# Ordering of the vector and scalar engines' reads of the transposed-merge PSUM tiles, ahead of the seven-product output stage

A Trainium2 kernel in raw Bass, reviewed for correctness before it was run.

## The reference

~~~python
import math
import jax, jax.numpy as jnp
from jax import lax
import numpy as np
D_MODEL = 4096
BATCH = 1
SEQ = 256
DEPTH = 1
CHUNK = 64
Q_BLOCK = 128
HEAD_DIM = 128
ATTN_WIDTH = D_MODEL // 2
ATTN_HEADS = ATTN_WIDTH // HEAD_DIM
RNN_WIDTH = D_MODEL // 2
RNN_BLOCKS = 16
RNN_BLOCK_DIM = RNN_WIDTH // RNN_BLOCKS
CONV_W = 4
RG_C = 8.0
N_BRANCH = 2
EPS = 1e-6
IN_SPLITS = (ATTN_WIDTH, ATTN_WIDTH, ATTN_WIDTH, ATTN_WIDTH, ATTN_HEADS, RNN_WIDTH, RNN_WIDTH)
IN_COLS = sum(IN_SPLITS)
kernel_name = "hybrid_fox_rglru_gated_merge"
def _rms(xf, eps=EPS):
    return xf * lax.rsqrt(jnp.mean(jnp.square(xf), axis=-1, keepdims=True) + eps)
def _split_cols(p):
    idx = np.cumsum(IN_SPLITS)[:-1].tolist()
    return jnp.split(p, idx, axis=-1)
def _forgetting_attention(q, k, v, log_f):
    B, H, S, Dh = q.shape
    n_blocks = S // Q_BLOCK
    scale = 1.0 / math.sqrt(Dh)
    F = jnp.cumsum(log_f, axis=-1)
    k_pos = jnp.arange(S)
    def block(i):
        start = i * Q_BLOCK
        q_blk = lax.dynamic_slice_in_dim(q, start, Q_BLOCK, axis=2)
        F_q = lax.dynamic_slice_in_dim(F, start, Q_BLOCK, axis=2)
        s = jnp.einsum('bhqd,bhkd->bhqk', q_blk, k) * scale
        s = s + (F_q[..., :, None] - F[..., None, :])
        q_pos = start + jnp.arange(Q_BLOCK)
        mask = q_pos[:, None] >= k_pos[None, :]
        s = jnp.where(mask, s, jnp.float32(-1e30))
        p = jax.nn.softmax(s, axis=-1)
        return jnp.einsum('bhqk,bhkd->bhqd', p, v)
    out = lax.map(block, jnp.arange(n_blocks))
    out = jnp.transpose(out, (1, 2, 0, 3, 4)).reshape(B, H, S, Dh)
    return out
def _causal_depthwise_conv(x, w, b):
    S = x.shape[1]
    xp = jnp.pad(x, ((0, 0), (CONV_W - 1, 0), (0, 0)))
    out = b
    for tap in range(CONV_W):
        out = out + xp[:, tap:tap + S, :] * w[tap]
    return out
def _rg_lru(xr, w_rg_a, b_rg_a, w_rg_x, b_rg_x, lru_lambda):
    B, S, W = xr.shape
    xb = xr.reshape(B, S, RNN_BLOCKS, RNN_BLOCK_DIM)
    r = jax.nn.sigmoid(jnp.einsum('bsnd,nde->bsne', xb, w_rg_a).reshape(B, S, W) + b_rg_a)
    i = jax.nn.sigmoid(jnp.einsum('bsnd,nde->bsne', xb, w_rg_x).reshape(B, S, W) + b_rg_x)
    log_a = -RG_C * r * jax.nn.softplus(-lru_lambda)
    a = jnp.exp(log_a)
    mult = jnp.sqrt(-jnp.expm1(2.0 * log_a))
    bx = mult * (i * xr)
    def combine(left, right):
        a_l, b_l = left
        a_r, b_r = right
        return a_l * a_r, a_r * b_l + b_r
    _, h = lax.associative_scan(combine, (a, bx), axis=1)
    return h
def setup_inputs(seed: int = 0) -> dict:
    key = jax.random.key(seed)
    ks = jax.random.split(key, 24)
    D = D_MODEL
    f32 = jnp.float32
    nrm = lambda k, shape, s: jax.random.normal(k, shape, f32) * s
    x = nrm(ks[0], (BATCH, SEQ, D), 1.0)
    c = nrm(ks[1], (BATCH, D), 1.0)
    w_ada = nrm(ks[2], (D, 3 * D), 0.5 * D ** -0.5)
    b_ada = nrm(ks[3], (3 * D,), 0.02)
    norm_w = 1.0 + nrm(ks[4], (D,), 0.02)
    w_in = nrm(ks[5], (D, IN_COLS), D ** -0.5)
    b_f = 3.0 + nrm(ks[6], (ATTN_HEADS,), 0.5)
    q_norm_w = 1.0 + nrm(ks[7], (HEAD_DIM,), 0.02)
    k_norm_w = 1.0 + nrm(ks[8], (HEAD_DIM,), 0.02)
    conv_w = nrm(ks[9], (CONV_W, RNN_WIDTH), CONV_W ** -0.5)
    conv_b = nrm(ks[10], (RNN_WIDTH,), 0.02)
    w_rg_a = nrm(ks[11], (RNN_BLOCKS, RNN_BLOCK_DIM, RNN_BLOCK_DIM), RNN_BLOCK_DIM ** -0.5)
    b_rg_a = nrm(ks[12], (RNN_WIDTH,), 0.02)
    w_rg_x = nrm(ks[13], (RNN_BLOCKS, RNN_BLOCK_DIM, RNN_BLOCK_DIM), RNN_BLOCK_DIM ** -0.5)
    b_rg_x = nrm(ks[14], (RNN_WIDTH,), 0.02)
    a_base = jax.random.uniform(ks[15], (RNN_WIDTH,), f32, 0.9, 0.999)
    sig_l = a_base ** (1.0 / RG_C)
    lru_lambda = jnp.log(sig_l) - jnp.log1p(-sig_l)
    w_br_attn = nrm(ks[16], (ATTN_WIDTH, D), ATTN_WIDTH ** -0.5)
    w_br_rnn = nrm(ks[17], (RNN_WIDTH, D), RNN_WIDTH ** -0.5)
    w_gate = nrm(ks[18], (D, N_BRANCH * D), D ** -0.5)
    b_gate = nrm(ks[19], (N_BRANCH * D,), 0.02)
    w_out = nrm(ks[20], (D, D), D ** -0.5)
    return {"x": x, "c": c, "w_ada": w_ada, "b_ada": b_ada, "norm_w": norm_w,
            "w_in": w_in, "b_f": b_f, "q_norm_w": q_norm_w, "k_norm_w": k_norm_w,
            "conv_w": conv_w, "conv_b": conv_b, "w_rg_a": w_rg_a, "b_rg_a": b_rg_a,
            "w_rg_x": w_rg_x, "b_rg_x": b_rg_x, "lru_lambda": lru_lambda,
            "w_br_attn": w_br_attn, "w_br_rnn": w_br_rnn, "w_gate": w_gate,
            "b_gate": b_gate, "w_out": w_out}
def reference(x, c, w_ada, b_ada, norm_w, w_in, b_f, q_norm_w, k_norm_w, conv_w, conv_b,
              w_rg_a, b_rg_a, w_rg_x, b_rg_x, lru_lambda, w_br_attn, w_br_rnn, w_gate,
              b_gate, w_out):
    dt = x.dtype
    f32 = jnp.float32
    B, S, D = x.shape
    mod = jnp.dot(jax.nn.silu(c.astype(f32)), w_ada.astype(f32)) + b_ada.astype(f32)
    shift, scale, gate_res = jnp.split(mod, 3, axis=-1)
    for _layer in range(DEPTH):
        h = _rms(x.astype(f32)) * norm_w.astype(f32)
        h = (h * (1.0 + scale[:, None, :]) + shift[:, None, :]).astype(dt)
        proj = jnp.einsum('bsd,de->bse', h, w_in)
        q, k, v, z_a, f_logit, x_r, z_r = _split_cols(proj)
        def heads(t):
            return t.reshape(B, S, ATTN_HEADS, HEAD_DIM).transpose(0, 2, 1, 3).astype(f32)
        qh = _rms(heads(q)) * q_norm_w.astype(f32)
        kh = _rms(heads(k)) * k_norm_w.astype(f32)
        vh = heads(v)
        log_f = jax.nn.log_sigmoid(f_logit.astype(f32) + b_f.astype(f32))
        log_f = jnp.transpose(log_f, (0, 2, 1))
        att = _forgetting_attention(qh, kh, vh, log_f)
        att = att.transpose(0, 2, 1, 3).reshape(B, S, ATTN_WIDTH)
        y_a = (att * jax.nn.silu(z_a.astype(f32))).astype(dt)
        y_a = jnp.einsum('bsw,wd->bsd', y_a, w_br_attn)
        xc = _causal_depthwise_conv(x_r.astype(f32), conv_w.astype(f32), conv_b.astype(f32))
        hr = _rg_lru(xc, w_rg_a.astype(f32), b_rg_a.astype(f32), w_rg_x.astype(f32),
                     b_rg_x.astype(f32), lru_lambda.astype(f32))
        y_r = (hr * jax.nn.silu(z_r.astype(f32))).astype(dt)
        y_r = jnp.einsum('bsw,wd->bsd', y_r, w_br_rnn)
        g = jax.nn.sigmoid(jnp.einsum('bsd,de->bse', h, w_gate).astype(f32) + b_gate.astype(f32))
        g_a, g_r = jnp.split(g, N_BRANCH, axis=-1)
        merged = (g_a * y_a.astype(f32) + g_r * y_r.astype(f32)).astype(dt)
        out = jnp.einsum('bsd,de->bse', merged, w_out)
        x = (x.astype(f32) + gate_res[:, None, :] * out.astype(f32)).astype(dt)
    return x
_drawn_inputs = setup_inputs
def setup_inputs(seed=0):
    import zlib
    import numpy as np
    out = dict(_drawn_inputs(seed))
    spreads = {}
    factors = {'b_ada': 3.884,
     'norm_w': 8.0,
     'b_f': 6.715,
     'q_norm_w': 8.0,
     'k_norm_w': 8.0,
     'conv_b': 6.569,
     'w_rg_a': 2.871,
     'b_rg_a': 64.0,
     'b_rg_x': 41.322,
     'b_gate': 21.846}
    for name, (base, spread) in spreads.items():
        noise = np.random.default_rng([zlib.crc32(name.encode()), seed]).standard_normal(out[name].shape)
        drawn = base * np.exp(spread * noise) if base else spread * noise
        out[name] = __import__('jax').numpy.asarray(drawn.astype(out[name].dtype))
    for name, factor in factors.items():
        out[name] = (out[name] * factor).astype(out[name].dtype)
    return out
~~~

## The kernel before

This version failed with a data race:

~~~text
PsumBankConflict: PSUM bank conflict (core 0): DVE READ(ps_t) and the earlier Activation READ(ps_t) both use PSUM bank 4, partitions 0-31, and nothing orders them: the earlier instruction is Activation instruction #1389 and engine DVE is only synchronized with Activation instructions through #1388. Two engines may not access one 2048-byte PSUM bank within the same 32-partition quadrant at the same time, reads included and whether or not their bytes overlap (here partitions 0-127 on Activation and 0-127 on DVE): the bank is one single-ported RAM per partition and the hardware does not arbitrate. On trn2 the NEFF runs to completion and NRT reports TRAINIUM_NC_ERROR_TYPE_PSUM_COLLISION (NRT_EXEC_COMPLETED_WITH_ERR, code 1004), a colliding read can return corrupted data and a colliding Activation or DVE write is mostly dropped; measured for every pairing of a PE write, an Activation read or write and a DVE read or write in one block, clean across quadrants and across banks. Order the two with a semaphore wait, or put them on different banks. (neuron-cc's scheduler fences such pairs, in a pass concourse does not run; Tile serializes the accesses to each PSUM bank.)
Prior Instruction I-7505 : ACT Activation wait:S[mt_t]>=1 out=[dt.float32@comb0_88_set:[[512, 128], [1, 512]]] in=[dt.float32@ps_t_set:[[1024, 128], [1, 512]], 0, 1, 0] func=ActivationFunctionType.Copy  update:S[comb_in]++1
[cut]
~~~

Parts that the change does not touch are left out, as marked.

~~~python
from contextlib import ExitStack
import concourse.bass as bass
from concourse import mybir
F32 = mybir.dt.float32
F32R = mybir.dt.float32r
ALU = mybir.AluOpType
ACT = mybir.ActivationFunctionType
AX = mybir.AxisListType
P = 128
D = 4096
SEQ = 256
NT = SEQ // P
KT = D // P
HEADS = 16
WIDTH = HEADS * P
BLOCKS = WIDTH // P
TAPS = 4
EPS = 1e-6
CW = 512
UK = 2
BPJ = CW // P
LAND = 4
PARTS = 2
ACCS = 2
CH = D // CW
GU = D // (UK * P)
RU = WIDTH // (UK * P)
XR_COL = 4 * WIDTH + HEADS
K_BLK, V_BLK, ZA_BLK, XR_BLK, ZR_BLK = 16, 32, 48, 64, 80
SINGLES = 6
SIZES = [1] * SINGLES + [2] * ((D // (UK * P) - SINGLES) // 2)
GROUPS = len(SIZES)
FROM_UNIT = [sum(SIZES[:g]) for g in range(GROUPS + 1)]
GROUP_OF = [g for g, size in enumerate(SIZES) for _ in range(size)]
ADA_T = D // P
CHANNELS = UK * P
FIRST_TILES = ADA_T // 2
TILE_AT = [FIRST_TILES * (k - 1) for k in FROM_UNIT]
TILES = TILE_AT[GROUPS]
FIRST_ACC = 6, 7
BY_PE, JOINED = 3, 12
WARM = 28
RING = 3
EARLY_SLOT = 0, 1, 2, 8, 9, 10, 11, 12, 13, 14
EARLY = len(EARLY_SLOT)
LAST_REST = 4
ADA_PACE = (4, 5), (10, 11)
TURN_AT, SCALE_AT, LOW_AT, READY = (0, 3, 4), (0, 5, 5), (0, 6, 7), (0, 7, 9)
LOG1P_TERMS = 7
RES_TILES = ADA_T
RES_SLOTS = 4
# ... lines 52 to 60 left out
FIRST_DONE = first_rows(ADA_T) + 1
ADA_DONE = []
for i in range(TILES):
    ADA_DONE.append((ADA_DONE[-1] if i else FIRST_DONE) + 2 // SIZES[tile_group(i)])
RING_COUNT = []
# ... lines 66 to 98 left out
PLAN = wave_plan()
ENDING = [j for j, _, k1 in PLAN if k1 == GU]
KINDS = [("za", ZA_BLK, 3 * WIDTH), ("q", 0, 0), ("k", K_BLK, WIDTH), ("v", V_BLK, 2 * WIDTH),
         ("zr", ZR_BLK, XR_COL + WIDTH), ("xr", XR_BLK, XR_COL)]
COLUMNS = {}
# ... lines 104 to 106 left out
JOBS = []
UNITS = []
# ... lines 109 to 114 left out
N_A = len(UNITS)
# ... lines 116 to 118 left out
N_R = len(UNITS)
# ... lines 120 to 122 left out
N_O = len(UNITS)
add_job("out", 0, GU, 0)
JOINT = (CH - 2) // 2
PATTERN = "SOOOOSOSOSOSOSOO"
SEVEN = [2 * i for i in range(PATTERN.count("S"))]
EIGHT = [p for p in range(GU) if p not in SEVEN]
JOINT_AT, SEVEN_AT = [], []
# ... lines 130 to 139 left out
N_END = len(UNITS)
add_job("out", CH - 1, GU, 0)
N_ALL = len(UNITS)
SEVENS = len(SEVEN)
COMB_AT = {N_O + 6 + 2 * i if i < 4 else N_O + GU + 2 + 4 * (i - 4): i for i in range(SEVENS)}
# ... lines 145 to 148 left out
N_W_JOBS = len(PLAN)
def last_unit(j):
    return JOBS[j][2] + JOBS[j][3] - 1
THIRD_END = group_last(GROUPS - 1)
ACC_OF, PRIOR = [], []
# ... lines 154 to 158 left out
FIRST_OUT = next(j for j in range(len(JOBS)) if JOBS[j][0] == "out")
LEFT_ACC, RIGHT_ACC = 1 - ACC_OF[FIRST_OUT], ACC_OF[FIRST_OUT]
for j in range(FIRST_OUT + 1, len(JOBS)):
    ACC_OF[j] = LEFT_ACC
LAST_THIRD = max(j for j in range(len(JOBS)) if ACC_OF[j] == ACCS)
# ... lines 164 to 168 left out
SEEDED = [j for j in range(len(JOBS)) if seeded(j)]
FREED = []
# ... lines 171 to 180 left out
FINAL = {}
# ... lines 182 to 187 left out
EMPTY_AT, SILU_AT = {}, {}
# ... lines 189 to 193 left out
N_F = group_at(GROUPS - 1, READY) + 1
# ... lines 195 to 203 left out
N_RQK = stat_u + 1
N_HEAD = max(N_RQK + 4, last_unit(FINAL["v", 3]) + 3, N_A - 39)
HEAD_STEPS = ("turn", "score", "probs", "value", "y")
PE_ORDER = ("score", "value", "y", "probs", "turn")
ACT_ORDER = ("turn", "probs", "score", "y")
DVE_ORDER = ("score", "probs", "value", "y")
HEADS_AT = {}
# ... lines 211 to 213 left out
N_HEADS_END = max(HEADS_AT)
FROW_AT = {}
# ... lines 216 to 218 left out
RG_EVERY = 10
RSUM_AT = [N_R + (q + 1) * 2 * (GU + RU) for q in range(CH // 2)]
RG_START = [max(N_HEADS_END + 3, N_A + 11) + RG_EVERY * n for n in range(BLOCKS)]
assert RG_START[-1] + RG_EVERY + 10 <= N_R + 5
MT_AT = {N_O - RU + 1 + 2 * k: k for k in range(CH)}
RES_AT = {}
# ... lines 225 to 242 left out
def build(nc, x, c, w_ada, b_ada, norm_w, w_in, b_f, q_norm_w, k_norm_w, conv_w, conv_b,
# ... lines 244 to 246 left out
    with ctx:
# ... lines 248 to 255 left out
        def psum(name, shape):
            return ctx.enter_context(nc.psum_tensor(name, shape, F32))
        def sem(name):
            return ctx.enter_context(nc.semaphore(name))
        K = 1024
# ... lines 261 to 284 left out
        x_out = at("x_out", [P, 2, NT, CW], F32, blk(88))
        comb_hi = at("comb_hi", [P, SEVENS, UK, NT, P], F32R, blk(16))
        comb_lo = at("comb_lo", [P, SEVENS, UK, NT, P], F32R, blk(16) + SEVENS * 2 * K)
        comb = [at(f"comb{i}", [P, UK, NT, P], F32, blk(32 + 4 * i)) for i in range(SEVENS)]
        tsum = at("tsum", [P, 4, CW], F32, blk(40))
        whole = at("whole", [P, 4, CW], F32, blk(48))
# ... lines 291 to 416 left out
        four_in = [sem(f"four_in{i}") for i in range(2)]
        comb_in, comb_rdy, comb_h, comb_l = sem("comb_in"), sem("comb_rdy"), sem("comb_h"), sem("comb_l")
        tsum_rdy, seven_hi, seven_lo, seven_done = (sem("tsum_rdy"), sem("seven_hi"), sem("seven_lo"),
                                                    sem("seven_done"))
# ... lines 421 to 440 left out
        f_dram = nc.dram_tensor("f_dram", (HEADS, SEQ), F32).ap()
# ... lines 442 to 467 left out
        def _(sp_):
# ... lines 469 to 499 left out
            def load_four(s):
                if s >= 2:
                    sp_.wait_ge(seven_lo, (s - 2) * 3 + 1)
                elif s == 0:
                    sp_.wait_ge(mt_rdy, CH)
                q, p = s // SEVENS, SEVEN[s % SEVENS]
                for i, kk in enumerate((1, 0)):
                    sp_.dma_start(four[:, s % 2, 2 * i:2 * i + 2].rearrange("p a n -> p (a n)"),
# ... lines 508 to 594 left out
        def _(act):
# ... lines 596 to 730 left out
            def keep_tiles(i):
                act.wait_ge(mt_t, i + 1)
                act.activation(comb[i][:], mt_ps[:, 0:UK], ACT.Copy).then_inc(comb_in, 1)
            def comb_round(i):
                act.wait_ge(comb_rdy, i + 1)
# ... lines 736 to 745 left out
            def keep_first(q):
                act.wait_ge(seven_done, (q + 1) * SEVENS)
                if q:
                    act.wait_ge(out_rdy, q + 1)
                else:
                    act.wait_ge(comb_l, SEVENS)
                act.activation(whole[:, 0], ps_c[:], ACT.Copy).then_inc(first_kept, 1)
            n_stat = n_silu = 0
            for n in range(PARTS, N_ALL):
# ... lines 755 to 757 left out
                if n + 1 in SEVEN_AT:
                    seven_round(SEVEN_AT.index(n + 1))
                if n - 1 in SEVEN_AT and SEVEN_AT.index(n - 1) % SEVENS == SEVENS - 1:
                    keep_first(SEVEN_AT.index(n - 1) // SEVENS)
                j = UNITS[n][0]
                if j in SEEDED and n == JOBS[j][2]:
# ... lines 764 to 826 left out
                if n - 2 in MT_AT:
                    mt_round(MT_AT[n - 2])
                    if MT_AT[n - 2] < SEVENS:
                        keep_tiles(MT_AT[n - 2])
        @block.vector
        def _(dve):
# ... lines 833 to 1012 left out
                    dve.tensor_tensor(merged[:, index], sums, gate[:], ALU.mult).then_inc(acc_free, 1)
                if kind == "br":
                    dve.wait_ge(gate_rdy, CH + index + 1)
                    dve.tensor_tensor(gate[:], sums, gate[:], ALU.mult).then_inc(acc_free, 1)
                    dve.wait_ge(acc_free, FREED[j][1])
                    dve.tensor_tensor(merged[:, index], merged[:, index], gate[:], ALU.add).then_inc(gate_used, 1)
                if kind == "out" and index == 0:
                    dve.wait_ge(xo_in[slot_of(0)], 16)
                    dve.wait_ge(rg_rdy, CH)
                    st.did(dve.tensor_tensor(sums, sums, res_gate[:, 0].unsqueeze(1).to_broadcast([P, NT, CW]), ALU.mult))
                    st.sync()
                    dve.tensor_tensor(x_out[:, slot_of(0)], sums, x_out[:, slot_of(0)], ALU.add).then_inc(out_rdy, 1)
            def comb_sums(i):
                dve.wait_ge(comb_in, i + 1)
                (a11, a21), (a12, a22) = [[comb[i][:, kk, t] for t in range(NT)] for kk in range(UK)]
                st.did(dve.tensor_tensor(a22, a21, a22, ALU.subtract))
                st.did(dve.tensor_tensor(a21, a21, a11, ALU.subtract))
                st.sync()
                st.did(dve.tensor_tensor(a11, a11, a22, ALU.subtract))
                st.sync()
                dve.tensor_tensor(a12, a12, a11, ALU.subtract).then_inc(comb_rdy, 1)
            def comb_low(i):
                dve.wait_ge(comb_h, i + 1)
                dve.tensor_tensor(comb_lo[:, i], comb[i][:], comb_hi[:, i].bitcast(F32), ALU.subtract).then_inc(comb_l, 1)
            def four_sums(s):
                b21, b22, b12 = [four[:, s % 2, i] for i in (0, 1, 3)]
                dve.wait_ge(four_in[s % 2], s // 2 * 32 + 32)
                if s:
                    dve.wait_ge(seven_hi, 3 * s)
                dve.tensor_tensor(tsum[:, 0:2], four[:, s % 2, 1:3], b12.unsqueeze(1).to_broadcast([P, 2, CW]), ALU.add
                                  ).then_inc(tsum_rdy, 1)
                dve.wait_ge(tsum_rdy, 2 * s + 1)
                st.did(dve.tensor_tensor(tsum[:, 2], tsum[:, 1], b22, ALU.add))
                st.sync()
                dve.tensor_tensor(tsum[:, 3], tsum[:, 2], b21, ALU.add).then_inc(tsum_rdy, 1)
            def seven_low(s):
                if s:
                    dve.wait_ge(seven_done, s)
                dve.wait_ge(seven_hi, 3 * s + 1)
                dve.tensor_tensor(raw_lo[:], four[:, s % 2, 0:3], raw_hi[:].bitcast(F32), ALU.subtract).then_inc(seven_lo, 1)
                dve.wait_ge(seven_hi, 3 * s + 2)
                dve.tensor_tensor(odd_lo[:], tsum[:, 0:2], odd_hi[:].bitcast(F32), ALU.subtract).then_inc(seven_lo, 1)
                dve.wait_ge(seven_hi, 3 * s + 3)
                dve.tensor_tensor(even_lo[:], tsum[:, 2:4], even_hi[:].bitcast(F32), ALU.subtract).then_inc(seven_lo, 1)
            def join_mixed(q):
                dve.wait_ge(seven_done, (q + 1) * SEVENS)
                dve.wait_ge(first_kept, q + 1)
                st.did(dve.tensor_tensor(whole[:, 3], ps_d[:], whole[:, 0], ALU.subtract))
                st.sync()
                st.did(dve.tensor_tensor(whole[:, 1:3], ps_t[:].rearrange("p a b c d -> p a (b c d)"),
                                         whole[:, 3:4].to_broadcast([P, 2, CW]), ALU.add))
                st.sync()
                dve.tensor_tensor(whole[:, 3], bank5, whole[:, 1], ALU.add).then_inc(mixed_free, 1)
            def join_left(q):
                dve.wait_ge(unit_done, JOINT_AT[q] + 2 * len(EIGHT) - 1)
                st.did(dve.tensor_tensor(whole[:, 0], accs[LEFT_ACC][:, 0], whole[:, 0], ALU.add))
                dve.tensor_tensor(whole[:, 1], accs[LEFT_ACC][:, 1], whole[:, 1], ALU.subtract).then_inc(plain_free, 1)
            def join_right(q):
                dve.wait_ge(unit_done, JOINT_AT[q] + 2 * len(EIGHT))
                dve.wait_ge(mixed_free, q + 1)
                st.did(dve.tensor_tensor(whole[:, 2], accs[RIGHT_ACC][:, 0], whole[:, 2], ALU.add))
                dve.tensor_tensor(whole[:, 3], accs[RIGHT_ACC][:, 1], whole[:, 3], ALU.add).then_inc(plain_free, 1)
            def gate_whole(q):
                sums = whole[:].rearrange("p (c t) n -> p c t n", c=2)
                st.sync()
                dve.wait_ge(plain_free, 2 * q + 2)
                st.did(dve.tensor_tensor(sums, sums, res_gate[:, 2 * q + 1:2 * q + 3].unsqueeze(2)
                                         .to_broadcast([P, 2, NT, CW]), ALU.mult))
                st.sync()
                for cc in (2 * q + 1, 2 * q + 2):
                    dve.wait_ge(xo_in[slot_of(cc)], (cc // 2 + 1) * 16)
                dve.tensor_tensor(x_out[:], sums, x_out[:], ALU.add).then_inc(out_rdy, 1)
            def silu_mul(j):
                b0 = COLUMNS[JOBS[j][1][0]][2]
                part = store[:, b0:b0 + BPJ]
                dve.tensor_tensor(part, accs[ACC_OF[j]].rearrange("p t (b d) -> p b t d", d=P), part,
                                  ALU.mult).then_inc(acc_free, 1)
            def f_step(off):
                part = lambda k: lt[:, k]
                if off == 7:
                    dve.wait_ge(bf_in, 16)
                    dve.wait_ge(f_shift, 1)
                    st.did(dve.scalar_tensor_tensor(lt[:, 5], bank4[0:HEADS, 0:SEQ], bf_col[:], f_more[:], ALU.add,
                                                    ALU.add))
                    st.sync()
                    st.did(dve.scalar_tensor_tensor(lt[:, 0], lt[:, 5], -1.0, lt[:, 5], ALU.mult, ALU.max), lf_in, 1)
                if off == 10:
                    dve.wait_ge(lf_e, 1)
                    log1p_ratio(part)
                if off == 11:
                    log1p_square(part)
                if off == 12:
                    log1p_terms(part, 6, 5)
                if off == 13:
                    log1p_terms(part, 4, 3)
                if off == 14:
                    log1p_terms(part, 2, 1)
                if off == 15:
                    log1p_end(part)
                    st.did(dve.tensor_scalar(lt[:, 5], lt[:, 5], 0.0, None, ALU.min))
                    st.sync()
                    st.did(dve.scalar_tensor_tensor(lt[:, 5], lt[:, 2], -2.0, lt[:, 5], ALU.mult, ALU.add))
                if off == 16:
                    st.did(dve.memset(lt[:, 4], 1.0))
                    st.sync()
                    dve.tensor_tensor_scan(ff[:], lt[:, 4], lt[:, 5], 0.0, ALU.mult, ALU.add).then_inc(f_sum, 1)
                if off == 22:
                    dve.wait_ge(f_turned, 1)
                    dve.tensor_copy(f_col[:].rearrange("p t h -> p (t h)"), bank4[:, 0:NT * HEADS]).then_inc(f_cols, 1)
            def head_pre(h):
                if h:
                    dve.wait_ge(turned, h)
                qk = store[:, 0:2 * HEADS].rearrange("p (s b) t d -> p s b t d", s=2)
                r = rqk[:].rearrange("p (s b) t -> p s b t", s=2)
                for s in range(2):
                    dve.tensor_tensor(qn[:, s], qk[:, s, h], r[:, s, h].unsqueeze(2).to_broadcast([P, NT, P]),
                                      ALU.mult).then_inc(qn_rdy, 1)
            def head_step(step, h):
                if step == "score":
                    dve.wait_ge(scored, h + 1)
                    dve.wait_ge(fh_rdy, h * 3 + 3)
                    st.did(dve.tensor_tensor(ps_s, ps_s, f_diff[:], ALU.subtract), masked, h + 1)
                    st.sync()
                    if h:
                        dve.wait_ge(pr_rdy, h * 2)
                    dve.tensor_reduce(mx[:, 0:1], ps_s[:, 0], AX.X, ALU.max, negate=True).then_inc(mx_rdy, 1)
                    dve.tensor_reduce(mx[:, 1:2], ps_s[:, 1:3], AX.XY, ALU.max, negate=True).then_inc(mx_rdy, 1)
                if step == "probs":
                    dve.wait_ge(pr_rdy, 2 * h + 2)
                    dve.reciprocal(rden[:, h % 2], den[:, h % 2]).then_inc(rden_rdy, 1)
                if step == "value":
                    dve.wait_ge(rden_rdy, h + 1)
                    dve.wait_ge(valued, h + 1)
                    if h:
                        dve.wait_ge(y_t, h)
                    for t in range(NT):
                        dve.scalar_tensor_tensor(yt[:, t], ps_o[:, t], rden[:, h % 2, t:t + 1], store[:, ZA_BLK + h, t],
                                                 ALU.mult, ALU.mult).then_inc(y_rdy, 1)
                if step == "y":
                    dve.wait_ge(ya_h, h + 1)
                    dve.tensor_tensor(ya_lo[:, h], ps_y, ya_hi[:, h].bitcast(F32), ALU.subtract
                                      ).then_inc(ya_rdy, 1)
            def rg_step(off, n):
                if off == 7:
                    dve.wait_ge(tap0, n + 1)
                    for back in range(1, TAPS):
                        tap = n + 16 * (TAPS - 1 - back)
                        st.did(dve.scalar_tensor_tensor(
                            xc[:, back:], rt[n % 2][:, 0:2].rearrange("p a b -> p (a b)")[:, :SEQ - back],
                            prm[:, tap:tap + 1], xc[:, back:], ALU.mult, ALU.add),
                            *((xc_rdy, n + 1) if back == TAPS - 1 else ()))
                        st.sync()
                if off == 8:
                    dve.wait_ge(wrg_h, n + 1)
                    dve.tensor_tensor(wrg_lo[:], wrg[:], wrg_hi[:].bitcast(F32), ALU.subtract).then_inc(wrg_split, 1)
                if off == 9:
                    dve.wait_ge(xc_h, n + 1)
                    dve.tensor_tensor(xc_lo[:], xc[:], xc_hi[:].bitcast(F32), ALU.subtract).then_inc(xc_split, 1)
                if off == RG_EVERY + 2:
                    dve.wait_ge(ri_rdy, n * 4 + 3)
                    st.did(dve.tensor_scalar(bx[:], th[:], 1.0, None, ALU.add))
                    st.sync()
                    st.did(dve.reciprocal(bx[:], bx[:]))
                if off == RG_EVERY + 3:
                    st.sync()
                    dve.scalar_tensor_tensor(bx[:], th[:], 1.3e-35, bx[:], ALU.max, ALU.mult
                                             ).then_inc(m2_rdy, 1)
                if off == RG_EVERY + 5:
                    dve.wait_ge(mult_rdy, n + 1)
                    dve.wait_ge(ri_rdy, n * 4 + 4)
                    if n:
                        dve.wait_ge(yr_h, n)
                    for b in (ri[:, 1], xc[:]):
                        st.did(dve.tensor_tensor(bx[:], bx[:], b, ALU.mult))
                        st.sync()
                    st.did(dve.tensor_tensor_scan(hh[:], av[:], bx[:], 0.0, ALU.mult, ALU.add))
                    st.sync()
                    st.did(dve.tensor_tensor(hh[:], rt[n % 2][:, 2:4].rearrange("p a b -> p (a b)"), hh[:],
                                             ALU.mult), hh_rdy, n + 1)
                if off == RG_EVERY + 8:
                    dve.wait_ge(yr_h, n + 1)
                    dve.tensor_tensor(yr_lo[:, n].rearrange("p t d -> p (t d)"), hh[:],
                                      yr_hi[:, n].rearrange("p t d -> p (t d)").bitcast(F32),
                                      ALU.subtract).then_inc(yr_rdy, 1)
            def res_sum(q, t):
                i = q * RES_TILES + t
                dve.wait_ge(res_in[i % RES_SLOTS], i // RES_SLOTS * 16 + 16)
                src = res_land[:, i % RES_SLOTS]
                if t == 0:
                    if q:
                        dve.wait_ge(rsum, q)
                    else:
                        dve.wait_ge(yr_rdy, BLOCKS)
                    ins = dve.tensor_scalar(racc[:], src, cvec[:, 0:1], None, ALU.mult)
                else:
                    dve.wait_ge(res_used, i)
                    ins = dve.scalar_tensor_tensor(racc[:], src, cvec[:, t:t + 1], racc[:], ALU.mult, ALU.add)
                ins.then_inc(res_used, 1)
            def mt_lo(k):
                dve.wait_ge(mt_h, k + 1)
                dve.tensor_tensor(h_lo[:, k * BPJ:(k + 1) * BPJ], mt_ps,
                                  h_hi[:, k * BPJ:(k + 1) * BPJ].bitcast(F32), ALU.subtract).then_inc(mt_rdy, 1)
            ada_at = {}
            for i in range(TILES):
                ada_at.setdefault(ada_use(i), []).append(i)
            n_silu = 0
            for n in range(N_ALL):
                soon = [j for j in EMPTY_AT.get(n, []) if j + 1 < len(JOBS) and JOBS[j + 1][3] <= 2 and n > THIRD_END]
                for j in soon:
                    empty(j)
                if n >= PARTS:
                    lo(n)
                if n in COMB_AT:
                    comb_sums(COMB_AT[n])
                if n - 2 in COMB_AT:
                    comb_low(COMB_AT[n - 2])
                if n + 2 in SEVEN_AT:
                    four_sums(SEVEN_AT.index(n + 2))
                if n + 1 in SEVEN_AT:
                    seven_low(SEVEN_AT.index(n + 1))
                if n - 1 in SEVEN_AT and SEVEN_AT.index(n - 1) % SEVENS == SEVENS - 1:
                    join_mixed(SEVEN_AT.index(n - 1) // SEVENS)
                for q in range(JOINT):
                    if n == JOINT_AT[q] + 2 * len(EIGHT):
                        join_left(q)
                        join_right(q)
                    if n == JOINT_AT[q] + 2 * len(EIGHT) + 1:
                        gate_whole(q)
                for i in ada_at.get(n, []):
                    if SIZES[tile_group(i)] == 1:
                        ada(i, 0)
                        if len(ada_at[n]) > 1:
                            ada(i, 1)
                for j in EMPTY_AT.get(n, []):
                    if j not in soon:
                        empty(j)
                if n in SILU_AT:
                    n_silu += 1
                    dve.wait_ge(z_sig, n_silu)
                    silu_mul(SILU_AT[n])
                for g in range(1, GROUPS):
                    if n == group_last(g) + 1:
                        low_sums(g)
                    if n == group_at(g, TURN_AT):
                        mod_group(g)
                    if n == group_at(g, LOW_AT):
                        low_tiles(g)
                for i in ada_at.get(n, []):
                    if SIZES[tile_group(i)] == 1 and len(ada_at[n]) == 1:
                        ada(i, 1)
                    elif SIZES[tile_group(i)] == 2:
                        ada(i, 0)
                if n == N_F + 3:
                    dve.wait_ge(wf_hi, 1)
                    dve.tensor_tensor(wf_parts[:, :, 2], wf[:], wf_parts[:, :, 0].bitcast(F32),
                                      ALU.subtract).then_inc(wf_rdy, 1)
                f_step(n - N_F)
                softplus(n - N_F - 22)
                if n == N_RQK:
                    dve.wait_ge(stat, 2 * HEADS * NT)
                    dve.tensor_scalar(rqk[:], rqk[:], 1.0 / P, EPS, ALU.mult, ALU.add).then_inc(stat_ms, 1)
                if n == N_RQK + 2:
                    dve.wait_ge(stat_sq, 1)
                    st.did(dve.reciprocal(rqk[:], rqk[:]))
                    st.sync()
                for step in DVE_ORDER:
                    if step in HEADS_AT.get(n - 2, {}):
                        head_step(step, HEADS_AT[n - 2][step])
                if "turn" in HEADS_AT.get(n + 1, {}):
                    head_pre(HEADS_AT[n + 1]["turn"])
                for b in range(BLOCKS):
                    rg_step(n - RG_START[b], b)
                if n in RES_AT:
                    res_sum(*RES_AT[n])
                if n + 1 in RSUM_AT:
                    q = RSUM_AT.index(n + 1)
                    dve.wait_ge(racc_h, q + 1)
                    dve.tensor_tensor(racc_lo[:], racc[:], racc_hi[:].bitcast(F32), ALU.subtract
                                      ).then_inc(racc_rdy, 1)
                if n - 2 in RSUM_AT:
                    q = RSUM_AT.index(n - 2)
                    dve.wait_ge(rsum, q + 1)
                    dve.wait_ge(rbias_in, q * 16 + 16)
                    for i, bank in enumerate((ps_c, ps_d)):
                        dve.tensor_tensor(res_gate[:, 2 * q + i], bank[:], res_gate[:, 2 * q + i], ALU.add
                                          ).then_inc(rg_rdy, 1)
                if n - 2 in MT_AT:
                    mt_lo(MT_AT[n - 2])
            cc = CH - 1
            dve.wait_ge(xo_in[slot_of(cc)], CH // 2 * 16)
            dve.wait_ge(out_rdy, JOINT + 1)
            for t in range(NT):
                dve.wait_ge(unit_done, N_ALL - 1 + t + 1)
                st.did(dve.tensor_tensor(whole[:, t], accs[ACC_OF[-1]][:, t], res_gate[:, cc], ALU.mult))
                st.sync()
                dve.tensor_tensor(x_out[:, slot_of(cc), t], whole[:, t], x_out[:, slot_of(cc), t], ALU.add
                                  ).then_inc(out_rdy, 1)
        @block.tensor
        def _(pe):
            def left(n):
                j, k = UNITS[n]
                parts = {"ba": (ya_hi, ya_lo), "br": (yr_hi, yr_lo)}.get(JOBS[j][0], (h_hi, h_lo))
                return [lambda kk, t, part=part: part[:, k * UK + kk, t] for part in parts]
            def unit(n):
                j, k = UNITS[n]
                l_hi, l_lo = left(n)
                first, last = n == JOBS[j][2], n == last_unit(j)
                sums = accs[ACC_OF[j]]
                added = j in SEEDED
                if JOBS[j][0] == "pair":
                    pair_unit(n)
                    return
                if first and added:
                    pe.wait_ge(seeded, SEEDED.index(j) + 1)
                elif n == N_END:
                    pe.wait_ge(plain_free, 2 * JOINT - 1)
                elif first and PRIOR[j] >= 0:
                    who, count = FREED[PRIOR[j]]
                    pe.wait_ge(freed_sem[who], count)
                pe.wait_ge(hi_rdy, n + 1)
                if n == N_ALL - 1:
                    last_unit_by_rows(sums, l_hi, l_lo, n)
                    return
                if n == 0:
                    for kk in range(UK):
                        if kk:
                            pe.wait_ge(h_rnd, kk)
                        else:
                            pe.wait_ge(first_rnd, 1)
                        for t in range(NT):
                            pe.matmul(sums[:, t], l_hi(kk, t), w_hi[:, 0, kk], start=kk == 0, stop=False)
                    pe.wait_ge(split_done, 1)
                    low = [(kk, t) for kk in range(UK) for t in range(NT)]
                    for kk, t in low[:-1]:
                        pe.matmul(sums[:, t], l_hi(kk, t), w_lo[:, 0, kk], start=False, stop=False)
                    for kk in range(UK):
                        pe.wait_ge(h_rdy, kk + 1)
                        for t in range(NT):
                            ins = pe.matmul(sums[:, t], l_lo(kk, t), w_hi[:, 0, kk], start=False,
                                            stop=last and (kk, t) == (UK - 1, 0))
                    ins.then_inc(hi_used, 1)
                    kk, t = low[-1]
                    pe.matmul(sums[:, t], l_hi(kk, t), w_lo[:, 0, kk], start=False, stop=last).then_inc(unit_done, 1)
                    return
                for kk in range(UK):
                    for t in range(NT):
                        pe.matmul(sums[:, t], l_hi(kk, t), w_hi[:, n % PARTS, kk],
                                  start=first and kk == 0 and not added, stop=False, skip_group_check=added)
                        ins = pe.matmul(sums[:, t], l_lo(kk, t), w_hi[:, n % PARTS, kk], start=False,
                                        stop=False, skip_group_check=added)
                ins.then_inc(hi_used, 1)
                low_weights(n, sums, l_hi, last, added)
            def pair_unit(n):
                j, p = UNITS[n]
                l_hi, l_lo = left(n)
                right, last = side(n), n >= last_unit(j) - 1
                sums = accs[RIGHT_ACC if right else LEFT_ACC]
                opens = n == JOBS[j][2] + 1
                pe.wait_ge(hi_rdy, n + 1)
                for kk in range(UK):
                    for t in range(NT):
                        pe.matmul(sums[:, t], l_hi(kk, t), w_hi[:, n % PARTS, kk],
                                  start=opens and (kk, t) == (0, 1), stop=False, skip_group_check=True)
                        ins = pe.matmul(sums[:, t], l_lo(kk, t), w_hi[:, n % PARTS, kk], start=False,
                                        stop=False, skip_group_check=True)
                ins.then_inc(hi_used, 1)
                low_weights(n, sums, l_hi, last, True)
            def seven_products(s):
                q, i = divmod(s, SEVENS)
                p, first, last = SEVEN[i], i == 0, i == SEVENS - 1
                if first and q:
                    pe.wait_ge(mixed_free, q)
                if first and not q:
                    pe.wait_ge(mt_rdy, CH)
                    pe.wait_ge(comb_in, SEVENS)
                    pe.wait_ge(rg_rdy, CH)
                if not q:
                    pe.wait_ge(comb_l, i + 1)
                tile = lambda kk, t: (h_hi[:, p * UK + kk, t], h_lo[:, p * UK + kk, t])
                mix = lambda kk, t: (comb_hi[:, i, kk, t], comb_lo[:, i, kk, t])
                pe.wait_ge(seven_lo, 3 * s + 1)
                product(ps_c[:], tile(0, 0), raw_hi[:, 2], raw_lo[:, 2], first, last)
                pe.wait_ge(seven_lo, 3 * s + 2)
                product(bank4, mix(0, 1), odd_hi[:, 0], odd_lo[:, 0], first, last)
                product(bank5, mix(1, 1), odd_hi[:, 1], odd_lo[:, 1], first, last)
                pe.wait_ge(seven_lo, 3 * s + 3)
                product(ps_d[:], mix(0, 0), even_hi[:, 0], even_lo[:, 0], first, last)
                if first and q:
                    pe.wait_ge(plain_free, 2 * q - 1)
                elif first:
                    pe.wait_ge(acc_free, FREED[FIRST_OUT - 1][1])
                product(accs[LEFT_ACC][:, 0], tile(1, 0), raw_hi[:, 0], raw_lo[:, 0], first, False)
                if first and q:
                    pe.wait_ge(plain_free, 2 * q)
                elif first:
                    pe.wait_ge(out_rdy, 1)
                product(accs[RIGHT_ACC][:, 0], mix(1, 0), raw_hi[:, 1], raw_lo[:, 1], first, False)
                product(accs[LEFT_ACC][:, 1], tile(1, 1), even_hi[:, 1], even_lo[:, 1], first, False
                        ).then_inc(seven_done, 1)
            def product(bank, tiles, high, low, first, last):
                pe.matmul(bank, tiles[0], high, start=first, stop=False, skip_group_check=True)
# ... lines 1414 to 1536 left out
            def mt_turn(k):
                if k:
                    pe.wait_ge(mt_rdy, k)
                    pe.wait_ge(comb_in, min(k, SEVENS))
                pe.wait_ge(gate_used, k + 1)
                for kk in range(BPJ):
# ... lines 1543 to 1613 left out
_INS = ["x", "c", "w_ada", "b_ada", "norm_w", "w_in", "b_f", "q_norm_w", "k_norm_w", "conv_w", "conv_b",
        "w_rg_a", "b_rg_a", "w_rg_x", "b_rg_x", "lru_lambda", "w_br_attn", "w_br_rnn", "w_gate", "b_gate",
        "w_out"]
def kernel(**inputs):
# ... lines 1618 to 1622 left out
    for name in _INS:
        a = np.ascontiguousarray(inputs[name])
        arrays[f"in_{name}"] = a
        args.append(nc.dram_tensor(f"in_{name}", a.shape, mybir.dt.from_np(a.dtype), kind="ExternalInput").ap())
    out = nc.dram_tensor("out_y", (1, SEQ, D), F32, kind="ExternalOutput").ap()
# ... lines 1628 to 1631 left out
~~~

## The change

The output projection computes part of its work with seven block products in place of eight, and needs fp32 copies of some transposed merged tiles. The scalar engine makes these copies in `keep_tiles`, straight from `mt_ps`, after it has written the rounded high half. The change makes the vector engine's `mt_lo`, which subtracts the high half from the same PSUM tiles, wait for that copy in the rounds that have one. The two engines then read banks 4 and 5 one after the other.

~~~diff
--- before.py
+++ after.py
@@ -1209,8 +1209,10 @@
                     ins = dve.scalar_tensor_tensor(racc[:], src, cvec[:, t:t + 1], racc[:], ALU.mult, ALU.add)
                 ins.then_inc(res_used, 1)
             def mt_lo(k):
                 dve.wait_ge(mt_h, k + 1)
+                if k < SEVENS:
+                    dve.wait_ge(comb_in, k + 1)
                 dve.tensor_tensor(h_lo[:, k * BPJ:(k + 1) * BPJ], mt_ps,
                                   h_hi[:, k * BPJ:(k + 1) * BPJ].bitcast(F32), ALU.subtract).then_inc(mt_rdy, 1)
             ada_at = {}
             for i in range(TILES):
~~~

## The check

The check is the build for the chip, then a run in the instruction-level simulator with its race detector on. The run must end, and the outputs must be finite and agree with the reference within bounds. The ways it can end:

A. it passes
B. a data race: two accesses to the same memory (SBUF, PSUM or DRAM) that nothing orders, a PSUM bank conflict among them
C. a semaphore race: a wait that different increments can meet, or an increment or clear that is not ordered with a wait and can change what the wait sees
D. deadlock or hang: instructions wait on each other for ever, whether the build finds the cycle, the simulator stops, or the run times out
E. NaN or inf turns up in an output or on the way
F. wrong values: finite, but they differ from the reference by more than the check allows
G. a read of memory that was never written or still holds another tile's data, or an access out of bounds
H. the build refuses the kernel: no space, an operand or instruction that the hardware rules do not allow, or a check of the builder such as low-precision accumulation
I. the chip stops the program with an error

## The review, before the run

**The changed wait.** In round k the scalar engine runs `mt_round(k)`, which `mt_h` reports, and then, for `k < SEVENS`, `keep_tiles(k)`. The latter reads `mt_ps[:, 0:UK]`, 512 floats in bank 4. `mt_lo(k)` reads all 1024 floats, banks 4 and 5. Waiting on `mt_h` alone covered instruction #1388 but not the copy at #1389, which is the reported conflict.

`PATTERN` has six S, so `SEVENS` is 6 and `CH` is 8. Rounds 0 to 5 now wait for `comb_in >= k+1`. Rounds 6 and 7 have no copy, so `mt_h` is enough. `comb_in` rises only in `keep_tiles`, once per round and on one engine, so no other increment can meet the wait.

**Deadlock from the new wait.** `keep_tiles(k)` needs only `mt_t >= k+1` and directly follows `mt_round(k)`, which the vector engine already awaited. PE's `mt_turn(k+1)` waits for `mt_rdy` and `comb_in` from round k. No cycle appears.

**Reuse of banks 4 to 7.**
- PE's next transpose waits for both readers.
- `seven_products(0)` waits for `mt_rdy` 8, `comb_in` 6 and `rg_rdy` 8 before it writes the four mixed banks.
- Later trips wait for `mixed_free`, which follows `first_kept`, so the scalar read of `ps_c` is covered too.
- `keep_first` reads `ps_c` while `join_mixed` reads `ps_d` and `ps_t`, and `join_mixed` waits for `first_kept` anyway.

**Accumulators.** `plain_free` is 2q+1 after `join_left(q)` and 2q+2 after `join_right(q)`. The waits for 2q-1, 2q and, at `N_END`, 5 match. `accs[RIGHT_ACC][:, 1]` has no seven-product, so `opens` starts it at (kk, t) = (0, 1) of the first right unit. The other three banks start in the first seven-product.

**SBUF aliases, at an inferred 1 KiB per block.**
- `comb[2]` and `comb[3]` lie under `tsum` (blocks 40–47). If the first seven-product sits at N_O+16, `four_sums(0)` comes at N_O+14. `comb_low(3)` comes earlier in that same pass and waits for `comb_h` 4.
- `comb_lo[2]` and `comb_lo[4]` lie over `comb[0]` and `comb[1]`.
- `comb[4]` and `comb[5]` lie under `whole`; `keep_first(0)` waits for `comb_l` 6.
- The step of four blocks fits each copy landing on a merged chunk already transposed, which `mt_t` orders. The placement of `merged` is not shown.

**Other counts.** `four_in` gets 2×16 per load against `s // 2 * 32 + 32`. A reload waits for `seven_lo` (s-2)*3+1, the last read of that buffer. `tsum_rdy` rises 2 per trip and `seven_hi` and `seven_lo` 3 per trip, matching their waits. `out_rdy >= q+1` frees `whole` after `gate_whole(q-1)`.

**Algebra.** The mixed tiles are A21−A22, A21−A11, A11−A21+A22 and A12−A11+A21−A22. The weight sums are B22+B12, B11+B12, B11+B12+B22 and the total of all four.
- C11 is A11·B11 + A12·B21.
- For C21, M6+M7−M1 is −A21·B11 + A22·(B11+B12+B22). Subtracting it from A22 times the total leaves A21·B11 + A22·B21.
- C12 and C22 also reduce correctly, and the (c t) order in `gate_whole` matches.

**Numerics.** High and low parts are kept for tiles and weight sums, so the extra additions should cost little. Each join instruction takes one PSUM tensor input, within the Trainium skill's limit in "PSUM — Partial Sum Buffer".

**Least trust.** The previous run stopped at transpose round 0, so it shows nothing about the seven-product stage that follows. The body of `seven_round`, the rest of `comb_round` after its wait, the sync-queue placement of `load_four` and the addresses of `four`, `raw_*`, `odd_*` and `even_*` are not shown. A missing wait there would be another race, and a badly placed load could block the weight stream. Every visible counterpart carries matching counts.

Chances: A 66%, B 15%, C 3%, D 6%, E 1%, F 5%, G 2%, H 1%, I 1%.

Forecast: A

## The result

The version failed with a data race.

~~~text
RaceCondition: Single-core race (core 0)
WRITE(tsum_94) without proper synchronization with prior op READ(comb2_90) which is DVE instruction #1907, but this WRITE is only synchronized with DVE instructions through #1906.
Prior Instruction I-13257 : DVE TensorTensor wait:S[comb_h]>=3 out=[dt.float32r@comb_lo_87_set+1024:[[3072, 128], [1, 512]]] in=[dt.float32@comb2_90_set:[[512, 128], [1, 512]], dt.float32@comb_hi_86_set+1024:[[3072, 128], [1, 512]]] op=AluOpType.subtract  update:S[comb_l]++1
Current Instruction I-13267 : DVE TensorTensor wait:S[four_in0]>=32 out=[dt.float32@tsum_94_set:[[2048, 128], [1, 1024]]] in=[dt.float32@four_96_set+512:[[4096, 128], [1, 1024]], dt.float32@four_96_set+1536:[[4096, 128], [0, 2], [1, 512]]] op=AluOpType.add  update:S[tsum_rdy]++1
~~~

## The repair

A later version passed the same check. Against the failing version:

~~~diff
--- before.py
+++ after.py
@@ -1033,18 +1033,21 @@
                 dve.tensor_tensor(a12, a12, a11, ALU.subtract).then_inc(comb_rdy, 1)
             def comb_low(i):
                 dve.wait_ge(comb_h, i + 1)
                 dve.tensor_tensor(comb_lo[:, i], comb[i][:], comb_hi[:, i].bitcast(F32), ALU.subtract).then_inc(comb_l, 1)
             def four_sums(s):
                 b21, b22, b12 = [four[:, s % 2, i] for i in (0, 1, 3)]
                 dve.wait_ge(four_in[s % 2], s // 2 * 32 + 32)
                 if s:
                     dve.wait_ge(seven_hi, 3 * s)
+                    dve.wait_ge(seven_lo, 3 * s)
+                else:
+                    dve.wait_ge(comb_l, 4)
                 dve.tensor_tensor(tsum[:, 0:2], four[:, s % 2, 1:3], b12.unsqueeze(1).to_broadcast([P, 2, CW]), ALU.add
                                   ).then_inc(tsum_rdy, 1)
                 dve.wait_ge(tsum_rdy, 2 * s + 1)
                 st.did(dve.tensor_tensor(tsum[:, 2], tsum[:, 1], b22, ALU.add))
                 st.sync()
                 dve.tensor_tensor(tsum[:, 3], tsum[:, 2], b21, ALU.add).then_inc(tsum_rdy, 1)
             def seven_low(s):
                 if s:
                     dve.wait_ge(seven_done, s)
~~~

## Why

**The shared bytes.** `comb[2]` sits at `blk(32 + 4 * i)` with i = 2, which is `blk(40)`. `tsum` is declared at `blk(40)` too. The first write of `four_sums` covers `tsum[:, 0:2]`, 1024 floats, and so lies over the 512 floats of `comb[2]`. The vector engine last reads `comb[2]` in `comb_low(2)`, the tool's prior instruction (`wait:S[comb_h]>=3`). The write is the first instruction of `four_sums(0)` (`wait:S[four_in0]>=32`).

Both are on the vector engine. For this pair the detector did not take issue order on one engine as completion. It asked for a wait that implies the read has ended. `comb_low(2)` reports its end on `comb_l`, and with s = 0 `four_sums` waits only for `four_in` before its first write.

**Why the tool says "through #1906".** For i < 4, `COMB_AT` puts `comb_sums(i)` at unit N_O+6+2i, and `comb_low(i)` comes two units later. At N_O+12 the vector engine therefore issues `comb_sums(3)` and then `comb_low(2)`, with nothing between them. `comb_low(2)` is #1907, so the last instruction of `comb_sums(3)`, which raises `comb_rdy` to 4, is #1906.

At N_O+14 `comb_low(3)` waits for `comb_h` 4. The scalar engine's `comb_round(3)` starts with `act.wait_ge(comb_rdy, i + 1)`, that is, `comb_rdy` 4. The wait on `comb_h` 4 therefore proves the vector engine complete through #1906, one instruction short of the read. `four_in0` gives less: its load waits for `mt_rdy` 8, and the last `mt_lo` is at N_O+9.

The placement of `four_sums(0)` after `comb_low(3)` depends on `SEVEN_AT`, which is not printed. The reported bound agrees with it.

**The change under review.** It closed the earlier bank conflict. All eight transpose rounds end before N_O+12, and this run went past them. The new message comes from code that the change did not touch, which the first failure had kept from being reached.

**The repair.** In the `else` branch, `dve.wait_ge(comb_l, 4)` removes the message. `comb_l` rises only in `comb_low`, in order, so 4 means that `comb_low(0)` to `comb_low(3)` have ended. The reads of `comb[2]` and of `comb[3]`, which lies further into `tsum`, are then over. This is a real ordering on the reader's own completion, so it cures the race. A value of 3 would already cover the reported read (not run).

`dve.wait_ge(seven_lo, 3 * s)` is never executed when s = 0, so it has no part in this message. It closes a hazard of the same kind on later trips: `seven_low(s-1)` reads `tsum[:, 0:2]` on the vector engine to form `odd_lo`, while `seven_hi`, as `seven_low` uses it, reports the scalar engine's rounding and not that read (the body of `seven_round` is not printed).

**Not settled.** The failing run stopped before any `four_sums` call with s ≥ 1. Whether the detector would have objected there without the `seven_lo` wait is not run. The repaired version ran only with both waits.

## On a chip

No harm on a chip is shown. The Trainium skill's "VectorE: DVE Perf Modes" reports stale data for a same-engine read after a write with no semaphore, gone with one intervening vector instruction; here a write follows a read and, by the unit counts, at least `comb_low(3)` stands between them. By that reading the detector's objection is probably the only effect, though no run on a chip settles it.

## The review in hindsight

The review found the overlap and then closed it wrongly: "`comb_low(3)` comes earlier in that same pass and waits for `comb_h` 4." It took issue order plus that wait as proof that `comb_low(2)` had finished reading `comb[2]`, and did not follow `comb_h` back to the vector instruction it vouches for.

The step was short. `comb_h` 4 follows `comb_rdy` 4, which `comb_sums(3)` raises at N_O+12, immediately before `comb_low(2)` in the same pass. The wait therefore stops one instruction before the read in question. The semaphore that does report the read is `comb_l`, and `four_sums(0)` never waits for it.

The code showed that the vector engine must wait for its own results: `four_sums` itself waits for `tsum_rdy` after its first write, and `st.sync()` stands before many instructions that read the result of an earlier one. The review used the right test two bullets later, where it closed the `whole` alias with "`keep_first(0)` waits for `comb_l` 6".

The least trust rightly named the seven-product stage as unproven, but it pointed at bodies not shown, while the missing wait was in printed lines. The review's account of the `mt_lo` change itself was right, and B was its second choice at 15%.

## What to carry to other kernels

Where two SBUF tensors share an address, look for a wait on the semaphore that the last reader itself raises, even if reader and writer are on the same engine. A wait that comes back through another engine proves completion only up to the latest instruction that the other engine had itself waited for, directly or through a third, so count which one it is. When a fix removes the first reported race, treat all code behind it as never yet checked.
